# A change to a kernel

A Trainium2 kernel in Tile for eight cores. Each change is traced through the code before it is run; then its result is given, and at the end why.

## The inputs

From the reference program:

~~~python
D_MODEL = 2048
BATCH = 1
SEQ = 256
DEPTH = 1
GRID_W = 64
CTX_LEN = 256
RET_HEADS = 8
RET_DK = 128
RET_DV = 128
RET_CHUNK = 128
RET_W = RET_HEADS * RET_DV
MLA_HEADS = 8
MLA_Q_LORA = 512
MLA_KV_LORA = 256
MLA_NOPE = 128
MLA_ROPE = 64
MLA_DV = 128
MLA_W = MLA_HEADS * MLA_DV
Q_BLOCK = 128
MIX_W = RET_W + MLA_W
IN_SIZES = (RET_HEADS * RET_DK, RET_HEADS * RET_DK, RET_W, RET_W, MLA_Q_LORA, MLA_KV_LORA, MLA_ROPE)
IN_W = sum(IN_SIZES)
N_GROUPS = 4
EXPERTS_PER_GROUP = 8
TOP_K = 2
D_EXPERT = 512
ROPE_BASE = 10000.0
EPS = 1e-6
DEEPNORM_ALPHA = (2.0 * DEPTH) ** 0.25
DEEPNORM_BETA = (8.0 * DEPTH) ** -0.25
F32 = jnp.float32
kernel_name = 'hybrid_retention_mla_hmoe_diffusion_block'
~~~

The reference program's inputs, by name, type and shape, before any split over the cores:

~~~text
x: bfloat16 [1, 256, 2048]
c: bfloat16 [1, 2048]
ctx: bfloat16 [1, 256, 2048]
c_ctx: bfloat16 [2048]
w_ada: bfloat16 [1, 2048, 12288]
b_ada: bfloat16 [1, 12288]
w_in: bfloat16 [1, 2048, 4928]
ret_decay: bfloat16 [1, 2, 8]
ret_gn_w: bfloat16 [1, 1024]
mla_q_norm: bfloat16 [1, 512]
mla_kv_norm: bfloat16 [1, 256]
w_uq: bfloat16 [1, 512, 1536]
w_ukv: bfloat16 [1, 256, 2048]
w_o: bfloat16 [1, 2048, 2048]
ln1_w: bfloat16 [1, 2048]
ln1_b: bfloat16 [1, 2048]
router_group_w: bfloat16 [1, 2048, 4]
router_group_b: bfloat16 [1, 4]
router_expert_w: bfloat16 [1, 4, 2048, 8]
router_expert_b: bfloat16 [1, 4, 8]
expert_w_gate: bfloat16 [1, 4, 8, 2048, 512]
expert_w_up: bfloat16 [1, 4, 8, 2048, 512]
expert_w_down: bfloat16 [1, 4, 8, 512, 2048]
ln2_w: bfloat16 [1, 2048]
ln2_b: bfloat16 [1, 2048]
~~~

## The kernel

This version passes the check below. Parts that the changes do not touch are left out, as marked.

~~~python
import numpy as np
from concourse import mybir
from contextlib import ExitStack
import concourse.bass as bass
from concourse.kernels.custom_comms.mesh import (
    tile_mesh_allgather_device as allgather, tile_mesh_alltoall_device as alltoall)
G = [list(range(8))]
ALL = ("core_a", "core_b", "hbm")
BF, F16, F32 = mybir.dt.bfloat16, mybir.dt.float16, mybir.dt.float32
AF = mybir.ActivationFunctionType
OP = mybir.AluOpType
EPS = 1e-6
ALPHA = 2.0 ** 0.25
D = 2048
C = 64
RING = 20
RING2 = 6
def input_shard_spec():
    ex = (None, ("core_a", "core_b"), "hbm", None, None)
    return {
        "expert_w_gate": ex, "expert_w_up": ex, "expert_w_down": ex,
        "w_uq": (None, None, ALL), "w_ukv": (None, None, ALL),
        "ret_decay": (None, None, ALL), "ret_gn_w": (None, ALL),
    }
def rope_tables():
    pos = np.arange(256)
    rows, cols = pos // 64, pos % 64
    def table(width):
        half = width // 2
        fr = 10000.0 ** (-np.arange(0, half, 2, dtype=np.float32) / half)
        cs, sn = [], []
        for p in (rows, cols):
            a = p[:, None].astype(np.float32) * fr[None].astype(np.float32)
            cs += [np.cos(a)]
            sn += [np.sin(a)]
        return np.concatenate(cs, 1), np.concatenate(sn, 1)
# ... lines 37 to 40 left out
def kernel(tc, ins, outs):
    nc = tc.nc
    V, A, P, T, S = nc.vector, nc.scalar, nc.gpsimd, nc.tensor, nc.sync
    out = outs[0]
    pid = S.partition_id()
    pida = A.partition_id()
# ... lines 47 to 50 left out
    sumk = np.zeros((128, 64), np.float16)
    for th in range(2):
# ... lines 53 to 55 left out
    csel = np.zeros((32, 15, 128), np.float16)
# ... lines 57 to 63 left out
    c_sel = nc.inline_tensor(csel, name="c_sel")
    c_rope = nc.inline_tensor(rope_tables(), name="c_rope")
    with ExitStack() as top:
        sb = top.enter_context(tc.sbuf_pool(name="sb", bufs=1))
# ... lines 68 to 70 left out
        right = bass.opposite_side(nc.default_side)
        pa = pha.enter_context(tc.sbuf_pool(name="pa", bufs=1))
        p1 = phb.enter_context(tc.sbuf_pool(name="p1", bufs=1, side=right))
        def ps(dt=F32):
            return psp.tile([128, 512 if dt == F32 else 1024], dt, name="ps", tag="ps")
        bulk = []
        def load(o, i, ahead=3, after=None):
            ins_ = S.dma_start(out=o, in_=i)
            if len(bulk) >= ahead:
                tc.add_manual_dep(ins_.ins, bulk[-ahead].ins.name, mybir.DependencyInfo(
                    mybir.DependencyClass.Sync, mybir.DependencyReason.DATA), reason="pace")
            if after is not None:
                tc.add_manual_dep(ins_.ins, after.ins.name, mybir.DependencyInfo(
                    mybir.DependencyClass.Sync, mybir.DependencyReason.DATA), reason="behind the exchange")
            bulk.append(ins_)
            return ins_
        def load_ada(pool, part):
            ts = []
            for hf in range(2):
                t = (pool.tile([128, 8, 256], BF, name="ada%d%d" % (part, hf), offset=4096 * (1 + 2 * part + hf)) if pool is pa
                     else wtile([128, 8, 256]))
                src = ins["w_ada"][0, :, bass.ds(pid * 256 + 2048 * part, 256)].rearrange("(p k) c -> p k c", p=128)
                load(t[:], src[:, 8 * hf:8 * hf + 8, :])
                ts.append(t)
            return ts
        xc = pa.tile([64, 2048], BF, name="xc", offset=0)
        for i, nm in enumerate(("x", "ctx")):
            for th in range(2):
                (S if i == 0 else A).dma_start(out=xc[32 * i + 16 * th:32 * i + 16 * th + 16, :],
                            in_=ins[nm][0, bass.ds((pid if i == 0 else pida) * 16 + 128 * th, 16), :])
        cc = sb.tile([128, 2, 16], BF, name="cc")
        k16 = sb.tile([128, 512], F16, name="k16")
        S.dma_start(out=k16[:], in_=c_f16[:, :])
        A.dma_start(out=cc[:, 0, :], in_=ins["c"].rearrange("o (p k) -> p (o k)", p=128))
        A.dma_start(out=cc[:, 1, :], in_=ins["c_ctx"].rearrange("(p k) -> p k", p=128))
        ropec = p1.tile([128, 2, 192], F32, name="ropec")
        A.dma_start(out=ropec[:], in_=c_rope[:, :, :])
        sel = sb.tile([32, 15, 128], F16, name="csel")
        A.dma_start(out=sel[:], in_=c_sel[:, :, :])
        brow = sb.tile([6, 256], BF, name="brow")
        S.dma_start(out=brow[:], in_=ins["b_ada"][0].rearrange("(j c) -> j c", j=6)[:, bass.ds(pid * 256, 256)])
        id16, tri16, blk16, iota16 = k16[:, 0:128], k16[:, 128:256], k16[:, 256:384], k16[:, 384:448]
        sumk = k16[:, 448:512]
        ada01 = [load_ada(pa, 0), load_ada(pa, 1)]
        mhalf = sb.tile([128, 8], F32, name="mhalf")
        P.memset(mhalf[:], -0.5)
        dec = p1.tile([128, 2], BF, name="dec")
        P.dma_start(out=dec[:], in_=ins["ret_decay"].rearrange("a b c -> a (b c)").broadcast_to([128, 2]))
        nrm = p1.tile([128, 6], BF, name="nrm")
        P.dma_start(out=nrm[:, 0:4], in_=ins["mla_q_norm"][0].rearrange("(p k) -> p k", p=128))
        P.dma_start(out=nrm[:, 4:6], in_=ins["mla_kv_norm"][0].rearrange("(p k) -> p k", p=128))
        one16 = sb.tile([128, 128], F16, name="one16")
        P.memset(one16[:], 1.0)
        dmat = p1.tile([128, 512], F32, name="dmat")
        P.iota(dmat[:].rearrange("p (a b) -> p a b", a=2), pattern=[[-128, 2], [1, 256]], base=0, channel_multiplier=-1,
               allow_small_or_imprecise_dtypes=True)
        def rstd(o, var_eps, n):
            P.tensor_tensor(out=o, in0=var_eps, in1=mhalf[:o.shape[0], 0:n], op=OP.pow)
        KS = 128.0 ** -0.5
        dd, dm = [], []
        for sgn in (0, 1):
            a_ = p1.tile([128, 512], F32, name="dd%d" % sgn, tag="pe%d" % sgn)
            b_ = p1.tile([128, 512], F32, name="dm%d" % sgn)
# ... lines 134 to 137 left out
        lg = p1.tile([128, 6], F32, name="lg")
        V.scalar_tensor_tensor(out=lg[:, 0:2], in0=dec[:], scalar=-1.0, in1=dec[:], op0=OP.mult, op1=OP.min)
        A.activation(out=lg[:, 2:4], in_=lg[:, 0:2], func=AF.Exp)
        A.activation(out=lg[:, 2:4], in_=lg[:, 2:4], func=AF.Ln, bias=1.0)
        sc = pa.tile([128, 2, 16], F32, name="sc", offset=26784)
        sth = pa.tile([128, 2, 16], F32, name="sth", offset=26912)
        sh = sb.tile([128, 16, 2, 2], F16, name="sh")
        A.activation(out=sth[:], in_=cc[:], func=AF.Tanh, scale=0.5)
        st6 = pa.tile([64, 4, 6], F32, name="st6", offset=26624)
        for j in range(4):
            V.bn_stats(out=st6[:, j, :], in_=xc[:, 512 * j:512 * j + 512])
        mv = pa.tile([64, 4], F32, name="mv", offset=26752)
        V.bn_aggr(out=mv[:, 0:2], in_=st6[:])
        V.tensor_scalar(out=mv[:, 1:2], in0=mv[:, 1:2], scalar1=EPS, scalar2=None, op0=OP.add)
        rstd(mv[:, 2:3], mv[:, 1:2], 1)
        xn = pa.tile([64, 2048], F16, name="xn", offset=20480)
        xto = pa.tile([128, 16, 64], F16, name="xto", offset=24576)
# ... lines 155 to 166 left out
        xtg = pa.tile([128, 8, 16, 64], F16, name="xtg", offset=28672)
        V.scalar_tensor_tensor(out=sc[:], in0=sth[:], scalar=1.0, in1=cc[:], op0=OP.add, op1=OP.mult)
        V.tensor_scalar(out=sc[:], in0=sc[:], scalar1=0.5, scalar2=None, op0=OP.mult)
        V.tensor_copy(sh[:, :, 0, :].rearrange("p k s -> p s k"), sc[:])
        V.tensor_tensor(out=sh[:, :, 1, :].rearrange("p k s -> p s k"), in0=sc[:],
                        in1=sh[:, :, 0, :].rearrange("p k s -> p s k"), op=OP.subtract)
        V.tensor_scalar(out=lg[:, 0:2], in0=dec[:], scalar1=0.0, scalar2=None, op0=OP.min)
        V.tensor_tensor(out=lg[:, 0:2], in0=lg[:, 0:2], in1=lg[:, 2:4], op=OP.subtract)
        nlg = p1.tile([128, 4], F32, name="nlg")
        V.tensor_scalar(out=nlg[:, 0:1], in0=lg[:, 1:2], scalar1=-1.0, scalar2=None, op0=OP.mult)
        V.tensor_scalar(out=nlg[:, 2:4], in0=lg[:, 0:2], scalar1=256.0, scalar2=None, op0=OP.mult)
        dk = p1.tile([128, 4, 256], F32, name="dk")
        dkc, dkx = dk[:, 0:2].rearrange("p a b -> p (a b)"), dk[:, 2:4].rearrange("p a b -> p (a b)")
        A.activation(out=dd[0][:], in_=dd[0][:], func=AF.Exp, scale=lg[:, 0:1])
        A.activation(out=dd[1][:], in_=dd[1][:], func=AF.Exp, scale=nlg[:, 0:1])
        dtmp = p1.tile([128, 512], F32, name="dtmp")
        A.activation(out=dkc, in_=dmat[:], func=AF.Exp, scale=lg[:, 0:1], bias=nlg[:, 2:3])
        A.activation(out=dtmp[:], in_=dmat[:], func=AF.Exp, scale=nlg[:, 0:1], bias=nlg[:, 3:4])
        id32 = sb.tile([128, 128], F32, name="id32")
        blk32 = sb.tile([128, 128], F32, name="blk32")
# ... lines 187 to 191 left out
        bcol = sb.tile([128, 6, 2], F32, name="bcol")
        V.tensor_copy(bcol[:].rearrange("p j h -> p h j"), pb_[:, 0:12].rearrange("p (h j) -> p h j", h=2))
        wlx = pa.tile([128, 16, 104], BF, name="wlx", offset=45056)
        load(wlx[:], after=pin, i=ins["w_in"][0, :, bass.ds(pid * 104 + 4096, 104)].rearrange("(k p) c -> p k c", p=128))
        wlc = pa.tile([128, 16, 40], BF, name="wlc", offset=48384)
        load(wlc[:], ins["w_in"][0, :, bass.ds(pid * 40 + 4608, 40)].rearrange("(k p) c -> p k c", p=128))
        wuq = p1.tile([128, 4, 192], BF, name="wuq")
        load(wuq[:], ins["w_uq"][0].rearrange("(p k) c -> p k c", p=128))
        wukv = p1.tile([128, 2, 256], BF, name="wukv")
        load(wukv[:], ins["w_ukv"][0].rearrange("(p k) c -> p k c", p=128))
        def ada_mm(dst, ts, h, n):
            for k in range(16):
                T.matmul(out=dst, lhsT=ts[k // 8][:, k % 8, 128 * h:128 * h + 128],
                         rhs=sh[:, k, :, 0:n], start=k == 0, stop=k == 15)
        mo = pa.tile([128, 2, 2, 2], F32, name="mo", offset=27040)
# ... lines 207 to 216 left out
        modg = pa.tile([128, 8, 2, 2, 2], F32, name="modg", offset=50944)
        with tc.collective(replica_groups=G, shared_outs=[xtg[:], modg[:]], sems=2, stream="x") as cc_:
# ... lines 219 to 228 left out
        xa = sb.tile([128, 512], F32, name="xa")
        A.activation(out=xa[:], in_=px[:], func=AF.Copy, scale=ALPHA)
        win = pa.tile([128, 16, 512], BF, name="win", offset=53248)
        def load_win(hf, after):
            for j in range(4):
                load(after=after, o=win[:, 8 * hf:8 * hf + 8, 128 * j:128 * j + 128],
                     i=ins["w_in"][0, 1024 * hf:1024 * hf + 1024, bass.ds(pid * 128 + 1024 * j, 128)].rearrange(
                         "(k p) c -> p k c", p=128))
        load_win(0, mo_in)
        xm = pa.tile([128, 16, 2, 256], F16, name="xm", offset=69632)
# ... lines 239 to 248 left out
                    (V if e_ == "V" else P).tensor_scalar(out=o_, in0=i_, scalar1=scl, scalar2=shf, op0=OP.mult, op1=OP.add)
        rope = p1.tile([128, 2, 384], F32, name="rope")
        for th in range(2):
# ... lines 252 to 261 left out
        lat = pa.tile([128, 288], F32, name="lat", offset=49664)
# ... lines 263 to 268 left out
        for th in range(2):
            V.tensor_copy(lat[:, 104 * th:104 * th + 104], pl[th][:, 0:104])
            lat_in = A.copy(out=lat[:, 208 + 40 * th:248 + 40 * th], in_=pl[2 + th][:, 0:40])
        lx = p1.tile([128, 2, 832], F32, name="lx", tag="lx")
        lc = p1.tile([128, 2, 320], F32, name="lc")
        cnk = p1.tile([128, 2048], F32, name="cnk", tag="t8a")
        cn = cnk[:, 0:1024].rearrange("p (a b) -> p a b", a=2)
        kn = cnk[:, 1024:2048].rearrange("p (a b) -> p a b", a=4)
        ckt = p1.tile([128, 2, 2048], F16, name="ckt", tag="t8b")
        cnt = ckt[:, :, 0:1024].rearrange("p l (a b) -> p l a b", a=4)
        knt = ckt[:, :, 1024:2048].rearrange("p l (a b) -> p l a b", a=2)
        qp = p1.tile([128, 2, 64], F32, name="qp")
        kp = p1.tile([128, 2, 64], F32, name="kp")
        with tc.collective(replica_groups=G, shared_outs=[lx[:], lc[:]], sems=2, stream="l") as cc_:
# ... lines 283 to 288 left out
        def do_rope(dst, src, th, n, nh, c0, s0):
            w = 4 * nh
            ct = rope[:, th, c0:c0 + w].unsqueeze(1).broadcast_to([128, n, w])
            t1 = p1.tile([128, 256], F32, name="rp1")
            t2 = p1.tile([128, 256], F32, name="rp2")
# ... lines 294 to 302 left out
        nrmf = p1.tile([128, 6], F32, name="nrmf")
        A.copy(out=nrmf[:], in_=nrm[:])
        V.tensor_tensor(out=dkx, in0=dd[0][:], in1=dm[0][:], op=OP.mult)
        V.tensor_tensor(out=dd[1][:], in0=dd[1][:], in1=dm[1][:], op=OP.mult)
        V.tensor_tensor(out=dkx, in0=dkx, in1=dd[1][:], op=OP.add)
        V.tensor_tensor(out=dkc, in0=dkc, in1=dtmp[:], op=OP.add)
        V.tensor_scalar(out=dkc, in0=dkc, scalar1=KS, scalar2=None, op0=OP.mult)
        load_win(1, lat_in)
        gnw = p1.tile([128, 128], BF, name="gnw")
        S.dma_start(out=gnw[:], in_=ins["ret_gn_w"].broadcast_to([128, 128]))
        lrow = sb.tile([4, 4, 512], BF, name="lrow")
        for i, nm in enumerate(("ln1_w", "ln1_b", "ln2_w", "ln2_b")):
            S.dma_start(out=lrow[:, i, :], in_=ins[nm][0].rearrange("(q c) -> q c", q=4))
        rb = sb.tile([32, 36], BF, name="rb")
        S.dma_start(out=rb[:, 0:4], in_=ins["router_group_b"][0:1, :].broadcast_to([32, 4]))
        S.dma_start(out=rb[:, 4:36], in_=ins["router_expert_b"].rearrange("o g e -> o (g e)").broadcast_to([32, 32]))
        qkvg = [ps(), ps()]
        kvc = [ps(), ps()]
        def main_x(hf, th):
            for k in range(8 * hf, 8 * hf + 8):
                T.matmul(out=qkvg[th][:], lhsT=xm[:, k, 0, 128 * th:128 * th + 128], rhs=win[:, k, :],
                         start=k == 0, stop=k == 15)
        def main_c(hf, th):
            for k in range(8 * hf, 8 * hf + 8):
                T.matmul(out=kvc[th][:, 0:256], lhsT=xm[:, k, 1, 128 * th:128 * th + 128],
                         rhs=win[:, k, 128:384], start=k == 0, stop=k == 15)
        for th in range(2):
            main_x(0, th)
        for th in range(2):
            main_c(0, th)
        def do_rope(dst, src, ct, st, n, w):
            t1 = p1.tile([128, 256], F32, name="rp1")
            t2 = p1.tile([128, 256], F32, name="rp2")
            t1v = t1[:, 0:n * w].rearrange("p (n w) -> p n w", n=n)
            t2v = t2[:, 0:n * w].rearrange("p (n w) -> p n w", n=n)
            V.tensor_tensor(out=t1v, in0=src, in1=ct, op=OP.mult)
            f = w // 4
            for a in range(2):
                v = [x.rearrange("p n (h a f) -> p n h a f", h=2, a=2) for x in (t2v, src, st)]
                for i in range(n) if n * 2 > 4 else [slice(0, n)]:
                    V.tensor_tensor(out=v[0][:, i, :, a, :], in0=v[1][:, i, :, 1 - a, :], in1=v[2][:, i, :, a, :], op=OP.mult)
            V.tensor_tensor(out=dst, in0=t1v, in1=t2v, op=OP.add)
        ss = p1.tile([128, 6], F32, name="ss")
        junk = p1.tile([128, 512], F32, name="junk", tag="pe1")
        junk2 = p1.tile([128, 512], F32, name="junk2", tag="pe0")
# ... lines 348 to 355 left out
        V.tensor_scalar(out=ss[:, 0:2], in0=ss[:, 0:2], scalar1=1.0 / 512, scalar2=EPS, op0=OP.mult, op1=OP.add)
        rs = p1.tile([128, 6], F32, name="rs")
        rstd(rs[:, 0:2], ss[:, 0:2], 2)
        do_rope(kp[:], lx[:, :, 768:832], rope[:, :, 256:320], rope[:, :, 320:384], 2, 64)
        V.tensor_scalar(out=ss[:, 2:6], in0=ss[:, 2:6], scalar1=1.0 / 256, scalar2=EPS, op0=OP.mult, op1=OP.add)
# ... lines 361 to 372 left out
        def wtile(shape):
            o = order[slot[0]]
            pool, o = (ring, o) if o < RING else (rings[0], o - RING)
            t = pool.tile(shape, BF, name="ew%d" % slot[0], offset=4096 * o)
            slot[0] += 1
            return t
        rings = []
        ada25 = [load_ada(ring, j) for j in (2, 3, 4)]
        wo = p1.tile([128, 2, 2048], BF, name="wo")
        for j in range(2):
            load(wo[:, j, :], ins["w_o"][0, bass.ds(pid * 128 + 1024 * j, 128), :])
        ada25.append(load_ada(ring, 5))
        rwg = sb.tile([128, 4, 4, 4], BF, name="rwg")
        rwe = sb.tile([128, 4, 4, 4, 8], BF, name="rwe")
        load(rwg[:], ins["router_group_w"][0].rearrange("(q p j) g -> p q j g", q=4, p=128))
        for g in range(4):
            load(rwe[:, g], ins["router_expert_w"][0, g].rearrange("(q p j) e -> p q j e", q=4, p=128))
        def mod_cols(j, ts):
            p_ = ps()
            for h in range(2):
                ada_mm(p_[:, 2 * h:2 * h + 2].unsqueeze(2), ts, h, 1)
            c_ = sb.tile([128, 2], F32, name="mc%d" % j)
            pv_ = p_[:, 0:4].rearrange("p (h l) -> p h l", h=2)
            V.tensor_tensor(out=c_[:], in0=pv_[:, :, 0], in1=bcol[:, j], op=OP.add)
            if j == 4:
                V.scalar_tensor_tensor(out=c_[:], in0=c_[:], scalar=1.0, in1=pv_[:, :, 1], op0=OP.add, op1=OP.add)
            else:
                V.tensor_tensor(out=c_[:], in0=c_[:], in1=pv_[:, :, 1], op=OP.add)
            return c_
        mrg2 = sb.tile([8, 1, 256], F32, name="mrg2")
        mrg345 = sb.tile([8, 3, 256], F32, name="mrg345")
        def mod_rows(cols, name):
            n = len(cols)
            mrow = (p1.tile([1, 1024], F32, name=name, tag="lx") if n > 1 else sb.tile([1, 256], F32, name=name))
# ... lines 407 to 416 left out
        def spread(row, name):
            p_ = ps()
            for b in range(2):
                T.matmul(out=p_[:, 256 * b:256 * b + 256], lhsT=sel8[:, b], rhs=row, start=True, stop=True)
            t = sb.tile([128, 512], F32, name=name)
            A.copy(out=t[:], in_=p_[:])
            return t[:]
        def spread_ln(i):
            pw_ = ps()
            T.matmul(out=pw_[:], lhsT=sel[0:4, 4], rhs=lrow[:, i], start=True, stop=True)
            t = sb.tile([128, 512], BF, name="lnw%d" % i)
            A.copy(out=t[:], in_=pw_[:])
            lnw.append(t)
        lnw = []
        sel8 = sb.tile([8, 10, 128], F32, name="sel8")
        V.tensor_copy(sel8[:], sel[0:8, 5:15])
        def split(dst, src, w):
            A.activation(out=dst[:, 0], in_=src, func=AF.Copy, scale=w)
            V.scalar_tensor_tensor(out=dst[:, 1], in0=src, scalar=w, in1=dst[:, 0], op0=OP.mult, op1=OP.subtract)
        for k2 in range(2):
            pc = ps()
# ... lines 438 to 444 left out
        kpt = p1.tile([64, 512], F32, name="kpt")
        for th in range(2):
# ... lines 447 to 454 left out
        A.copy(out=kpt[:], in_=ppk[:64])
        main_x(1, 0)
        pqp = ps()
        for th in range(2):
# ... lines 459 to 463 left out
        qn = p1.tile([128, 256], F32, name="qn")
# ... lines 465 to 469 left out
        kno = p1.tile([128, 512], F32, name="kno")
# ... lines 471 to 474 left out
        A.copy(out=kno[:], in_=pkn[:])
        main_x(1, 1)
        ppe = ps()
        qpt = p1.tile([64, 256], F32, name="qpt")
        for th in range(2):
            T.transpose(out=ppe[:64, 128 * th:128 * th + 128], in_=qp[:, th], identity=id32[:])
        V.tensor_copy(qpt[:], ppe[:64, 0:256])
        qk = p1.tile([128, 2, 2, 128], F16, name="qk")
        kc = p1.tile([128, 2, 128], F16, name="kc")
        vv = p1.tile([128, 4, 128], F16, name="vv")
        sg = p1.tile([128, 2, 128], F32, name="sg")
        tg = p1.tile([128, 2, 128], F32, name="tg")
        def rope_main(th):
            A.copy(out=vv[:, 2 + th, :], in_=qkvg[th][:, 256:384])
            A.activation(out=tg[:, th], in_=qkvg[th][:, 384:512], func=AF.Tanh, scale=0.5)
            do_rope(qk[:, th], qkvg[th][:, 0:256].rearrange("p (n w) -> p n w", n=2),
                    rope[:, th, 0:128].unsqueeze(1).broadcast_to([128, 2, 128]),
                    rope[:, th, 128:256].unsqueeze(1).broadcast_to([128, 2, 128]), 2, 128)
        rope_main(0)
        pp = p1.tile([128, 2, 512], F16, name="pp")
        SCL = 192.0 ** -0.5
        psc = [ps(), ps()]
        mxs, pes = [], []
        def scores(th):
            T.matmul(out=psc[th][:], lhsT=qn[:, 128 * th:128 * th + 128], rhs=kno[:], start=True, stop=False)
            T.matmul(out=psc[th][:], lhsT=qpt[:, 128 * th:128 * th + 128], rhs=kpt[:], start=False, stop=True)
            mx = p1.tile([128, 8], F32, name="mx", tag="mx%d" % th)
            V.tensor_reduce(out=mx[:, 0:1], in_=psc[th][:], axis=mybir.AxisListType.X, op=OP.max)
            V.tensor_scalar(out=mx[:, 1:2], in0=mx[:, 0:1], scalar1=-SCL, scalar2=None, op0=OP.mult)
            pe_ = p1.tile([128, 512], F32, name="pe_", tag="pe%d" % th)
            A.activation(out=pe_[:], in_=psc[th][:], func=AF.Exp, scale=SCL, bias=mx[:, 1:2], accum_out=mx[:, 2:3])
            mxs.append(mx)
            pes.append(pe_)
# ... lines 508 to 510 left out
        for th in range(2):
# ... lines 512 to 514 left out
        for th in range(2):
# ... lines 516 to 518 left out
        for th in range(2):
            T.transpose(out=pq[:, 128 * th:128 * th + 128], in_=qk[:, th, 0, :], identity=id16)
            T.transpose(out=pq[:, 512 + 128 * th:640 + 128 * th], in_=qk[:, th, 1, :], identity=id16)
        for th in range(2):
            T.transpose(out=pq[:, 256 + 128 * th:384 + 128 * th], in_=kc[:, th, :], identity=id16)
        qkt = p1.tile([128, 768], F16, name="qkt")
        A.copy(out=qkt[:], in_=pq[:, 0:768])
        vm = p1.tile([128, 4, 128], F16, name="vm")
# ... lines 527 to 531 left out
        A.copy(out=vm[:].rearrange("p a b -> p (a b)"), in_=pv[:])
        ppt = ps(F16)
        pt_s = p1.tile([128, 4, 256], F16, name="pt_s")
        for th in range(2):
# ... lines 536 to 538 left out
        at = p1.tile([128, 4, 256], F16, name="at")
# ... lines 540 to 546 left out
        A.copy(out=pt_s[:].rearrange("p a b -> p (a b)"), in_=ppt[:])
        for th in range(2):
# ... lines 549 to 551 left out
        for th in range(2):
# ... lines 553 to 555 left out
        mixT = p1.tile([128, 2, 256], F16, name="mixT")
# ... lines 557 to 559 left out
        A.copy(out=mixT[:, 1], in_=pat[:, 0:256])
        ret = p1.tile([128, 2, 128], F16, name="ret")
        m2 = p1.tile([128, 2, 4], F32, name="m2")
        on = p1.tile([128, 2, 128], F32, name="on")
        for th in range(2):
            s6 = p1.tile([128, 6], F32, name="s6", tag="s6%d" % th)
            V.bn_stats(out=s6[:], in_=po[:, 128 * th:128 * th + 128])
            V.bn_aggr(out=m2[:, th, 0:2], in_=s6[:])
        V.tensor_scalar(out=m2[:, :, 2], in0=m2[:, :, 1], scalar1=EPS, scalar2=None, op0=OP.add)
        rstd(m2[:, :, 3], m2[:, :, 2], 2)
        for th in range(2):
            V.scalar_tensor_tensor(out=on[:, th], in0=po[:, 128 * th:128 * th + 128], scalar=m2[:, th, 0:1], in1=sg[:, th],
                                   op0=OP.subtract, op1=OP.mult)
        for th in range(2):
# ... lines 574 to 576 left out
        for th in range(2):
# ... lines 578 to 580 left out
        part = p1.tile([128, 4, 2, 512], F16, name="part", tag="t8a")
# ... lines 582 to 591 left out
        recv = p1.tile([128, 8, 512], F16, name="recv", tag="t8b")
        with tc.collective(replica_groups=G, shared_outs=[mr2[1][:], recv[:], mrg345[:]], sems=3, stream="wo") as cc_:
# ... lines 594 to 599 left out
            mr = mod_rows(mcols, "mr")
            i3 = cc_.remote_dma_broadcast_einops(mr[1][:].rearrange("r j c -> r (j c)"), mr[0],
                                                 remote_sem=cc_.sems[2], repeat="R p f -> S (R p) f")
            cc_.wait_inc(cc_.sems[1], i2, acquire=[recv[:]])
            cc_.wait_inc(cc_.sems[2], i3, acquire=[mr[1][:]])
        gate1 = spread(mr2[1][:, 0], "gate1")
        spread_ln(0)
        spread_ln(1)
        mix = ps()
        for r in range(8):
            T.matmul(out=mix[:], lhsT=id16, rhs=recv[:, r], start=r == 0, stop=r == 7)
        shift2, scale2 = spread(mr[1][:, 0], "shift2"), spread(mr[1][:, 1], "scale2")
        phb.close()
        p2 = ph2.enter_context(tc.sbuf_pool(name="p2", bufs=1, side=right, reuse_waits="tile"))
        rings.append(ph2.enter_context(tc.sbuf_pool(name="ring2", bufs=1, side=right, reuse_waits="tile")))
        chunks = {}
        for e in range(4):
            for gu, nm in enumerate(("expert_w_gate", "expert_w_up")):
                for c4 in range(4):
                    w = wtile([128, 4, 512])
                    load(w[:], ins[nm][0, 0, e, 512 * c4:512 * c4 + 512].rearrange("(k p) f -> p k f", p=128))
                    chunks[e, gu, c4] = w
            for c4 in range(4):
                if e == 3:
                    w = wtile([128, 4, 512])
                    load(w[:], ins["expert_w_down"][0, 0, e, :, 512 * c4:512 * c4 + 512].rearrange("(k p) f -> p k f", p=128))
                else:
                    w = wtile([128, 2048])
                    load(w[:], ins["expert_w_down"][0, 0, e, 128 * c4:128 * c4 + 128])
                chunks[e, 2, c4] = w
        rwf = p2.tile([128, 4, 4, 36], F32, name="rwf")
        V.tensor_copy(rwf[:, :, :, 0:4], rwg[:])
        for g in range(4):
            V.tensor_copy(rwf[:, :, :, 4 + 8 * g:12 + 8 * g], rwe[:, g])
        ida = p2.tile([128, 128], F32, name="ida")
        V.tensor_scalar(out=ida[:], in0=id32[:], scalar1=ALPHA, scalar2=None, op0=OP.mult)
        def norm_stats(u):
            s6 = p2.tile([128, 6], F32, name="ls6", tag="ls6")
            m = p2.tile([128, 8], F32, name="lm", tag="lm")
# ... lines 639 to 648 left out
        def affine_norm(dst, u, w, b):
            mu, rs_ = norm_stats(u)
            tmp = p2.tile([128, 512], F32, name="tmp", tag="tmp")
            V.scalar_tensor_tensor(out=tmp[:], in0=u, scalar=mu, in1=w, op0=OP.subtract, op1=OP.mult)
            V.scalar_tensor_tensor(out=dst, in0=tmp[:], scalar=rs_, in1=b, op0=OP.mult, op1=OP.add)
        u = p2.tile([128, 512], F32, name="u")
        h = p2.tile([128, 512], F32, name="h")
        V.tensor_tensor(out=u[:], in0=mix[:], in1=gate1, op=OP.mult)
        V.tensor_tensor(out=u[:], in0=u[:], in1=xa[:], op=OP.add)
        affine_norm(h[:], u[:], lnw[0][:], lnw[1][:])
        t32 = p2.tile([128, 512], F32, name="t32")
        t16 = p2.tile([128, 512], F16, name="t16")
        affine_norm(t32[:], h[:], scale2, shift2)
        V.tensor_copy(t16[:], t32[:])
        tg_ = p2.tile([128, 4, 2, 512], F16, name="tgath", tag="q8a")
        allgather(tc, tg_[:].rearrange("p q h c -> p (q h) c"), t16[:], "R (a tl) c -> S (R tl) a c",
                  sizes={"tl": 16}, replica_groups=G, stream="tg")
        ptt = ps()
        for j in range(4):
            T.transpose(out=ptt[:, 128 * j:128 * j + 128], in_=t32[:].rearrange("p (f j) -> p j f", j=4)[:, j], identity=id32[:])
        ttT = p2.tile([128, 4, 128], F32, name="ttT")
        A.copy(out=ttT[:].rearrange("p j q -> p (j q)"), in_=ptt[:])
        plg = ps()
        for q in range(4):
# ... lines 673 to 675 left out
        lgt = p2.tile([32, 36], F32, name="lgt")
        V.tensor_tensor(out=lgt[:], in0=plg[:32, 0:36], in1=rb[:], op=OP.add)
        rt = p2.tile([32, 16], F32, name="rt")
        oh = p2.tile([32, 2, 4], F32, name="oh")
        em = p2.tile([32, 4, 8], F32, name="em")
        ex = p2.tile([32, 32], F32, name="ex")
        s2 = p2.tile([32, 32], F32, name="s2")
        gt = p2.tile([32, 32], F32, name="gt")
        emf = em[:].rearrange("p g e -> p (g e)")
        X = mybir.AxisListType.X
        V.tensor_reduce(out=rt[:, 0:1], in_=lgt[:, 0:4], axis=X, op=OP.max, negate=True)
        V.tensor_scalar(out=oh[:, 0], in0=lgt[:, 0:4], scalar1=rt[:, 0:1], scalar2=0.0, op0=OP.add, op1=OP.is_equal)
        A.activation(out=rt[:, 4:8], in_=lgt[:, 0:4], func=AF.Exp, bias=rt[:, 0:1], accum_out=rt[:, 1:2])
        V.tensor_scalar(out=oh[:, 1], in0=oh[:, 0], scalar1=-1.0, scalar2=1e30, op0=OP.add, op1=OP.mult)
        V.tensor_tensor(out=em[:], in0=lgt[:, 4:36].rearrange("p (g e) -> p g e", g=4),
                        in1=oh[:, 0].unsqueeze(2).broadcast_to([32, 4, 8]), op=OP.mult)
        V.tensor_tensor(out=em[:], in0=em[:], in1=oh[:, 1].unsqueeze(2).broadcast_to([32, 4, 8]), op=OP.add)
        V.max(out=rt[:, 8:16], in_=emf)
        V.tensor_scalar(out=ex[:], in0=emf, scalar1=rt[:, 8:9], scalar2=None, op0=OP.subtract)
        A.activation(out=ex[:], in_=ex[:], func=AF.Exp)
        V.tensor_scalar(out=s2[:], in0=emf, scalar1=rt[:, 9:10], scalar2=None, op0=OP.is_ge)
        V.scalar_tensor_tensor(out=s2[:], in0=ex[:], scalar=1.0, in1=s2[:], op0=OP.mult, op1=OP.mult, accum_out=rt[:, 2:3])
        V.tensor_tensor(out=rt[:, 2:3], in0=rt[:, 2:3], in1=rt[:, 1:2], op=OP.mult)
        V.reciprocal(out=rt[:, 3:4], in_=rt[:, 2:3])
        V.tensor_scalar(out=gt[:], in0=s2[:], scalar1=rt[:, 3:4], scalar2=None, op0=OP.mult)
        gx = p2.tile([128, 2, 4], F32, name="gx")
# ... lines 702 to 704 left out
        mk = p2.tile([128, 8], F16, name="mk")
# ... lines 706 to 710 left out
        pos = p2.tile([128, 8], F32, name="pos")
        V.tensor_scalar(out=pos[:], in0=mk[:], scalar1=-1024.0, scalar2=1024.0, op0=OP.mult, op1=OP.add)
        V.tensor_tensor(out=pos[:], in0=pos[:], in1=ppos[:, 0:8], op=OP.add)
        selt = p2.tile([128, 8, 64], F16, name="sel")
        selg = p2.tile([128, 8, 64], F16, name="selg")
# ... lines 716 to 718 left out
        tsel = p2.tile([128, 16, 256], F16, name="tsel", tag="q8b")
# ... lines 720 to 732 left out
        sgt = p2.tile([128, 2, 2, 128], F16, name="sgt")
# ... lines 734 to 738 left out
        ysel = p2.tile([128, 2, 2048], F16, name="ysel")
        ypart = p2.tile([128, 2, 4, 512], F16, name="ypart")
        recv2 = p2.tile([128, 4, 2, 512], F16, name="recv2", tag="q8b")
        def down(e, n, hid):
            py = ps()
            o64 = slice(64 * (e % 2), 64 * (e % 2) + 64)
            for ft in range(4):
                rhs = chunks[e, 2, n][:, ft, :] if e == 3 else chunks[e, 2, ft][:, 512 * n:512 * n + 512]
                T.matmul(out=py[o64, :], lhsT=hid[:, ft, :], rhs=rhs, start=ft == 0, stop=ft == 3)
            A.copy(out=ysel[o64, e // 2, 512 * n:512 * n + 512], in_=py[o64, :])
        for e in range(4):
            pgu = ps()
            for gu in range(2):
                for ft in range(4):
                    o_ = pgu[:, 256 * gu + 64 * ft:256 * gu + 64 * ft + 64]
                    for k in range(16):
                        T.matmul(out=o_, lhsT=chunks[e, gu, k // 4][:, k % 4, 128 * ft:128 * ft + 128],
                                 rhs=tsel[:, k, 64 * e:64 * e + 64], start=k == 0, stop=k == 15)
            th_ = p2.tile([128, 256], F32, name="th_", tag="th_")
            A.activation(out=th_[:], in_=pgu[:, 0:256], func=AF.Tanh, scale=0.5)
            V.scalar_tensor_tensor(out=th_[:], in0=th_[:], scalar=1.0, in1=pgu[:, 0:256], op0=OP.add, op1=OP.mult)
            hid = p2.tile([128, 4, 64], F16, name="hid", tag="hid%d" % (e % 2))
            V.scalar_tensor_tensor(out=hid[:].rearrange("p a b -> p (a b)"), in0=th_[:], scalar=0.5,
                                   in1=pgu[:, 256:512], op0=OP.mult, op1=OP.mult)
            if e < 3:
                for n in range(4):
                    down(e, n, hid)
                if e == 1:
                    g2b = p2.tile([128, 4, 512], F32, name="g2b")
                    for q in range(4):
                        pg2 = ps()
                        for b in range(2):
                            T.matmul(out=pg2[:, 256 * b:256 * b + 256], lhsT=sel8[:, 2 + 2 * q + b], rhs=mr[1][:, 2], start=True, stop=True)
                        A.copy(out=g2b[:, q], in_=pg2[:])
                continue
            acc = ps()
            T.matmul(out=acc[:], lhsT=ida[:], rhs=h[:], start=True, stop=False, skip_group_check=True)
            def combine(n):
                for th in range(2):
                    py = ps()
                    for pr_ in range(2):
                        T.matmul(out=py[:], lhsT=sgt[:, pr_, th], rhs=ysel[:, pr_, 512 * n:512 * n + 512],
                                 start=pr_ == 0, stop=pr_ == 1)
                    V.tensor_tensor(out=ypart[:, th, n], in0=py[:], in1=g2b[:, n], op=OP.mult)
                alltoall(tc, recv2[:, n], ypart[:, :, n], "R (S tl) th c -> S (R tl) th c", sizes={"tl": 16},
                         replica_groups=G, stream="y%d" % n)
            def ysum(n):
                for th in range(2):
                    T.matmul(out=acc[32 * n:32 * n + 32, :], lhsT=sumk[:, 32 * th:32 * th + 32],
                             rhs=recv2[:, n, th], start=False, stop=th == 1, skip_group_check=True, tile_position=(0, 32 * n))
            down(e, 0, hid)
            for n in range(4):
                if n < 3:
                    down(e, n + 1, hid)
                combine(n)
                if n > 1:
                    ysum(n - 2)
            ysum(2)
            ysum(3)
        ob = p2.tile([128, 512], BF, name="ob")
        og = p2.tile([128, 4, 2, 512], BF, name="og", tag="q8a")
        ogv = og[:].rearrange("p q h c -> p (q h) c")
        mu, rs_ = norm_stats(acc[:])
        tmp = p2.tile([128, 512], F32, name="tmp", tag="tmp")
        with tc.collective(replica_groups=G, shared_outs=[og[:]], sems=2, stream="og") as cc_:
# ... lines 804 to 822 left out
~~~

## The check

Each version is built for the chip and then run in the instruction-level simulator with its race detector on. The run must end, and the outputs must be finite and agree with the reference within bounds. A version can fail by a data race, a semaphore race, a deadlock, NaN or inf, wrong values, a read of memory that it has not written, or a refusal by the build. The simulator fills memory that was never written with NaN and refuses most reads of bytes that still belong to an earlier tile. Tile gives a tile its slot at its first write; tiles of one tag take their slots in the order in which the code first writes them, while other ready work may be reordered; a deadlock over slots is found when the kernel is built.

## Change 1, to the kernel above

~~~diff
--- before.py
+++ after.py
@@ -15,6 +15,7 @@
 C = 64
 RING = 20
 RING2 = 6
+HOLD = 16
 def input_shard_spec():
     ex = (None, ("core_a", "core_b"), "hbm", None, None)
     return {
@@ -73,6 +74,10 @@
         p1 = phb.enter_context(tc.sbuf_pool(name="p1", bufs=1, side=right))
         def ps(dt=F32):
             return psp.tile([128, 512 if dt == F32 else 1024], dt, name="ps", tag="ps")
+        def warm(n):
+            for _ in range(n):
+                w_ = ps()
+                T.matmul(out=w_[:], lhsT=id16, rhs=k16[:, 0:512], start=True, stop=True)
         bulk = []
         def load(o, i, ahead=3, after=None):
             ins_ = S.dma_start(out=o, in_=i)
@@ -94,24 +99,23 @@
                 ts.append(t)
             return ts
         xc = pa.tile([64, 2048], BF, name="xc", offset=0)
+        cc = sb.tile([128, 2, 16], BF, name="cc")
+        k16 = sb.tile([128, 512], F16, name="k16")
+        sel = sb.tile([32, 15, 128], F16, name="csel")
+        ropec = p1.tile([128, 2, 192], F32, name="ropec")
+        brow = sb.tile([6, 256], BF, name="brow")
         for i, nm in enumerate(("x", "ctx")):
             for th in range(2):
-                (S if i == 0 else A).dma_start(out=xc[32 * i + 16 * th:32 * i + 16 * th + 16, :],
-                            in_=ins[nm][0, bass.ds((pid if i == 0 else pida) * 16 + 128 * th, 16), :])
-        cc = sb.tile([128, 2, 16], BF, name="cc")
-        k16 = sb.tile([128, 512], F16, name="k16")
+                A.dma_start(out=xc[32 * i + 16 * th:32 * i + 16 * th + 16, :],
+                            in_=ins[nm][0, bass.ds(pida * 16 + 128 * th, 16), :])
+        ada01 = [load_ada(pa, 0)]
+        S.dma_start(out=cc[:, 0, :], in_=ins["c"].rearrange("o (p k) -> p (o k)", p=128))
+        S.dma_start(out=cc[:, 1, :], in_=ins["c_ctx"].rearrange("(p k) -> p k", p=128))
         S.dma_start(out=k16[:], in_=c_f16[:, :])
-        A.dma_start(out=cc[:, 0, :], in_=ins["c"].rearrange("o (p k) -> p (o k)", p=128))
-        A.dma_start(out=cc[:, 1, :], in_=ins["c_ctx"].rearrange("(p k) -> p k", p=128))
-        ropec = p1.tile([128, 2, 192], F32, name="ropec")
-        A.dma_start(out=ropec[:], in_=c_rope[:, :, :])
-        sel = sb.tile([32, 15, 128], F16, name="csel")
-        A.dma_start(out=sel[:], in_=c_sel[:, :, :])
-        brow = sb.tile([6, 256], BF, name="brow")
+        ada01.append(load_ada(pa, 1))
         S.dma_start(out=brow[:], in_=ins["b_ada"][0].rearrange("(j c) -> j c", j=6)[:, bass.ds(pid * 256, 256)])
         id16, tri16, blk16, iota16 = k16[:, 0:128], k16[:, 128:256], k16[:, 256:384], k16[:, 384:448]
         sumk = k16[:, 448:512]
-        ada01 = [load_ada(pa, 0), load_ada(pa, 1)]
         mhalf = sb.tile([128, 8], F32, name="mhalf")
         P.memset(mhalf[:], -0.5)
         dec = p1.tile([128, 2], BF, name="dec")
@@ -119,6 +123,8 @@
         nrm = p1.tile([128, 6], BF, name="nrm")
         P.dma_start(out=nrm[:, 0:4], in_=ins["mla_q_norm"][0].rearrange("(p k) -> p k", p=128))
         P.dma_start(out=nrm[:, 4:6], in_=ins["mla_kv_norm"][0].rearrange("(p k) -> p k", p=128))
+        P.dma_start(out=sel[:], in_=c_sel[:, :, :])
+        P.dma_start(out=ropec[:], in_=c_rope[:, :, :])
         one16 = sb.tile([128, 128], F16, name="one16")
         P.memset(one16[:], 1.0)
         dmat = p1.tile([128, 512], F32, name="dmat")
@@ -308,14 +314,6 @@
         V.tensor_tensor(out=dkc, in0=dkc, in1=dtmp[:], op=OP.add)
         V.tensor_scalar(out=dkc, in0=dkc, scalar1=KS, scalar2=None, op0=OP.mult)
         load_win(1, lat_in)
-        gnw = p1.tile([128, 128], BF, name="gnw")
-        S.dma_start(out=gnw[:], in_=ins["ret_gn_w"].broadcast_to([128, 128]))
-        lrow = sb.tile([4, 4, 512], BF, name="lrow")
-        for i, nm in enumerate(("ln1_w", "ln1_b", "ln2_w", "ln2_b")):
-            S.dma_start(out=lrow[:, i, :], in_=ins[nm][0].rearrange("(q c) -> q c", q=4))
-        rb = sb.tile([32, 36], BF, name="rb")
-        S.dma_start(out=rb[:, 0:4], in_=ins["router_group_b"][0:1, :].broadcast_to([32, 4]))
-        S.dma_start(out=rb[:, 4:36], in_=ins["router_expert_b"].rearrange("o g e -> o (g e)").broadcast_to([32, 32]))
         qkvg = [ps(), ps()]
         kvc = [ps(), ps()]
         def main_x(hf, th):
@@ -382,11 +380,19 @@
         for j in range(2):
             load(wo[:, j, :], ins["w_o"][0, bass.ds(pid * 128 + 1024 * j, 128), :])
         ada25.append(load_ada(ring, 5))
+        gnw = p1.tile([128, 128], BF, name="gnw")
+        S.dma_start(out=gnw[:], in_=ins["ret_gn_w"].broadcast_to([128, 128]))
+        lrow = sb.tile([4, 4, 512], BF, name="lrow")
+        for i, nm in enumerate(("ln1_w", "ln1_b", "ln2_w", "ln2_b")):
+            S.dma_start(out=lrow[:, i, :], in_=ins[nm][0].rearrange("(q c) -> q c", q=4))
+        rb = sb.tile([32, 36], BF, name="rb")
+        S.dma_start(out=rb[:, 0:4], in_=ins["router_group_b"][0:1, :].broadcast_to([32, 4]))
+        S.dma_start(out=rb[:, 4:36], in_=ins["router_expert_b"].rearrange("o g e -> o (g e)").broadcast_to([32, 32]))
         rwg = sb.tile([128, 4, 4, 4], BF, name="rwg")
         rwe = sb.tile([128, 4, 4, 4, 8], BF, name="rwe")
-        load(rwg[:], ins["router_group_w"][0].rearrange("(q p j) g -> p q j g", q=4, p=128))
+        S.dma_start(out=rwg[:], in_=ins["router_group_w"][0].rearrange("(q p j) g -> p q j g", q=4, p=128))
         for g in range(4):
-            load(rwe[:, g], ins["router_expert_w"][0, g].rearrange("(q p j) e -> p q j e", q=4, p=128))
+            S.dma_start(out=rwe[:, g], in_=ins["router_expert_w"][0, g].rearrange("(q p j) e -> p q j e", q=4, p=128))
         def mod_cols(j, ts):
             p_ = ps()
             for h in range(2):
@@ -602,6 +608,7 @@
                                                  remote_sem=cc_.sems[2], repeat="R p f -> S (R p) f")
             cc_.wait_inc(cc_.sems[1], i2, acquire=[recv[:]])
             cc_.wait_inc(cc_.sems[2], i3, acquire=[mr[1][:]])
+        warm(4)
         gate1 = spread(mr2[1][:, 0], "gate1")
         spread_ln(0)
         spread_ln(1)
@@ -609,24 +616,45 @@
         for r in range(8):
             T.matmul(out=mix[:], lhsT=id16, rhs=recv[:, r], start=r == 0, stop=r == 7)
         shift2, scale2 = spread(mr[1][:, 0], "shift2"), spread(mr[1][:, 1], "scale2")
+        g2h = sb.tile([8, 2, 256], F16, name="g2h")
+        A.copy(out=g2h[:, 0], in_=mr[1][:, 2])
+        P.tensor_tensor(out=g2h[:, 1], in0=mr[1][:, 2], in1=g2h[:, 0], op=OP.subtract)
+        g2b = sb.tile([128, 4, 512], F32, name="g2b")
+        def spread_gate2(q):
+            pg2 = ps()
+            for b in range(2):
+                for l in range(2):
+                    T.matmul(out=pg2[:, 256 * b:256 * b + 256], lhsT=sel[0:8, 7 + 2 * q + b], rhs=g2h[:, l],
+                             start=l == 0, stop=l == 1)
+            A.copy(out=g2b[:, q], in_=pg2[:])
+        for q in range(3):
+            spread_gate2(q)
         phb.close()
         p2 = ph2.enter_context(tc.sbuf_pool(name="p2", bufs=1, side=right, reuse_waits="tile"))
         rings.append(ph2.enter_context(tc.sbuf_pool(name="ring2", bufs=1, side=right, reuse_waits="tile")))
         chunks = {}
-        for e in range(4):
-            for gu, nm in enumerate(("expert_w_gate", "expert_w_up")):
-                for c4 in range(4):
-                    w = wtile([128, 4, 512])
-                    load(w[:], ins[nm][0, 0, e, 512 * c4:512 * c4 + 512].rearrange("(k p) f -> p k f", p=128))
-                    chunks[e, gu, c4] = w
-            for c4 in range(4):
-                if e == 3:
-                    w = wtile([128, 4, 512])
-                    load(w[:], ins["expert_w_down"][0, 0, e, :, 512 * c4:512 * c4 + 512].rearrange("(k p) f -> p k f", p=128))
-                else:
-                    w = wtile([128, 2048])
-                    load(w[:], ins["expert_w_down"][0, 0, e, 128 * c4:128 * c4 + 128])
-                chunks[e, 2, c4] = w
+        def weights():
+            for kind, e in (("gu", 0), ("gu", 1), ("d", 0), ("gu", 2), ("d", 1), ("gu", 3), ("d", 2), ("d", 3)):
+                for gu, nm in enumerate(("expert_w_gate", "expert_w_up") if kind == "gu" else ()):
+                    for c4 in range(4):
+                        w = wtile([128, 4, 512])
+                        load(w[:], ins[nm][0, 0, e, 512 * c4:512 * c4 + 512].rearrange("(k p) f -> p k f", p=128))
+                        chunks[e, gu, c4] = w
+                        yield
+                for c4 in range(4 if kind == "d" else 0):
+                    if e == 3:
+                        w = wtile([128, 4, 512])
+                        load(w[:], ins["expert_w_down"][0, 0, e, :, 512 * c4:512 * c4 + 512].rearrange("(k p) f -> p k f", p=128))
+                    else:
+                        w = wtile([128, 2048])
+                        load(w[:], ins["expert_w_down"][0, 0, e, 128 * c4:128 * c4 + 128])
+                    chunks[e, 2, c4] = w
+                    yield
+        stream = weights()
+        def fetch(n):
+            for _, _ in zip(range(n), stream):
+                pass
+        fetch(HOLD)
         rwf = p2.tile([128, 4, 4, 36], F32, name="rwf")
         V.tensor_copy(rwf[:, :, :, 0:4], rwg[:])
         for g in range(4):
@@ -656,16 +684,24 @@
         V.tensor_tensor(out=u[:], in0=mix[:], in1=gate1, op=OP.mult)
         V.tensor_tensor(out=u[:], in0=u[:], in1=xa[:], op=OP.add)
         affine_norm(h[:], u[:], lnw[0][:], lnw[1][:])
+        spread_gate2(3)
+        warm(3)
         t32 = p2.tile([128, 512], F32, name="t32")
         t16 = p2.tile([128, 512], F16, name="t16")
         affine_norm(t32[:], h[:], scale2, shift2)
-        V.tensor_copy(t16[:], t32[:])
+        warm(4)
+        t16i = V.tensor_copy(t16[:], t32[:])
+        w0 = len(bulk)
+        fetch(48)
+        tc.add_manual_dep(bulk[w0].ins, t16i.ins.name, mybir.DependencyInfo(
+            mybir.DependencyClass.Sync, mybir.DependencyReason.DATA), reason="behind the exchange")
         tg_ = p2.tile([128, 4, 2, 512], F16, name="tgath", tag="q8a")
         allgather(tc, tg_[:].rearrange("p q h c -> p (q h) c"), t16[:], "R (a tl) c -> S (R tl) a c",
                   sizes={"tl": 16}, replica_groups=G, stream="tg")
         ptt = ps()
         for j in range(4):
             T.transpose(out=ptt[:, 128 * j:128 * j + 128], in_=t32[:].rearrange("p (f j) -> p j f", j=4)[:, j], identity=id32[:])
+        warm(1)
         ttT = p2.tile([128, 4, 128], F32, name="ttT")
         A.copy(out=ttT[:].rearrange("p j q -> p (j q)"), in_=ptt[:])
         plg = ps()
@@ -673,6 +709,7 @@
             for j in range(4):
                 T.matmul(out=plg[:32, 0:36], lhsT=ttT[:, j, 32 * q:32 * q + 32],
                          rhs=rwf[:, q, j, :], start=q == 0 and j == 0, stop=q == 3 and j == 3)
+        warm(18)
         lgt = p2.tile([32, 36], F32, name="lgt")
         V.tensor_tensor(out=lgt[:], in0=plg[:32, 0:36], in1=rb[:], op=OP.add)
         rt = p2.tile([32, 16], F32, name="rt")
@@ -746,7 +783,8 @@
                 rhs = chunks[e, 2, n][:, ft, :] if e == 3 else chunks[e, 2, ft][:, 512 * n:512 * n + 512]
                 T.matmul(out=py[o64, :], lhsT=hid[:, ft, :], rhs=rhs, start=ft == 0, stop=ft == 3)
             A.copy(out=ysel[o64, e // 2, 512 * n:512 * n + 512], in_=py[o64, :])
-        for e in range(4):
+        hids = {}
+        def gate_up(e):
             pgu = ps()
             for gu in range(2):
                 for ft in range(4):
@@ -754,47 +792,44 @@
                     for k in range(16):
                         T.matmul(out=o_, lhsT=chunks[e, gu, k // 4][:, k % 4, 128 * ft:128 * ft + 128],
                                  rhs=tsel[:, k, 64 * e:64 * e + 64], start=k == 0, stop=k == 15)
-            th_ = p2.tile([128, 256], F32, name="th_", tag="th_")
-            A.activation(out=th_[:], in_=pgu[:, 0:256], func=AF.Tanh, scale=0.5)
+                if gu == 0:
+                    th_ = p2.tile([128, 256], F32, name="th_", tag="th_")
+                    A.activation(out=th_[:], in_=pgu[:, 0:256], func=AF.Tanh, scale=0.5)
             V.scalar_tensor_tensor(out=th_[:], in0=th_[:], scalar=1.0, in1=pgu[:, 0:256], op0=OP.add, op1=OP.mult)
             hid = p2.tile([128, 4, 64], F16, name="hid", tag="hid%d" % (e % 2))
             V.scalar_tensor_tensor(out=hid[:].rearrange("p a b -> p (a b)"), in0=th_[:], scalar=0.5,
                                    in1=pgu[:, 256:512], op0=OP.mult, op1=OP.mult)
-            if e < 3:
-                for n in range(4):
-                    down(e, n, hid)
-                if e == 1:
-                    g2b = p2.tile([128, 4, 512], F32, name="g2b")
-                    for q in range(4):
-                        pg2 = ps()
-                        for b in range(2):
-                            T.matmul(out=pg2[:, 256 * b:256 * b + 256], lhsT=sel8[:, 2 + 2 * q + b], rhs=mr[1][:, 2], start=True, stop=True)
-                        A.copy(out=g2b[:, q], in_=pg2[:])
-                continue
-            acc = ps()
-            T.matmul(out=acc[:], lhsT=ida[:], rhs=h[:], start=True, stop=False, skip_group_check=True)
-            def combine(n):
-                for th in range(2):
-                    py = ps()
-                    for pr_ in range(2):
-                        T.matmul(out=py[:], lhsT=sgt[:, pr_, th], rhs=ysel[:, pr_, 512 * n:512 * n + 512],
-                                 start=pr_ == 0, stop=pr_ == 1)
-                    V.tensor_tensor(out=ypart[:, th, n], in0=py[:], in1=g2b[:, n], op=OP.mult)
-                alltoall(tc, recv2[:, n], ypart[:, :, n], "R (S tl) th c -> S (R tl) th c", sizes={"tl": 16},
-                         replica_groups=G, stream="y%d" % n)
-            def ysum(n):
-                for th in range(2):
-                    T.matmul(out=acc[32 * n:32 * n + 32, :], lhsT=sumk[:, 32 * th:32 * th + 32],
-                             rhs=recv2[:, n, th], start=False, stop=th == 1, skip_group_check=True, tile_position=(0, 32 * n))
-            down(e, 0, hid)
+            hids[e] = hid
+        gate_up(0)
+        for e in range(3):
+            gate_up(e + 1)
             for n in range(4):
-                if n < 3:
-                    down(e, n + 1, hid)
-                combine(n)
-                if n > 1:
-                    ysum(n - 2)
-            ysum(2)
-            ysum(3)
+                down(e, n, hids[e])
+        e, hid = 3, hids[3]
+        acc = ps()
+        T.matmul(out=acc[:], lhsT=ida[:], rhs=h[:], start=True, stop=False, skip_group_check=True)
+        def combine(n):
+            for th in range(2):
+                py = ps()
+                for pr_ in range(2):
+                    T.matmul(out=py[:], lhsT=sgt[:, pr_, th], rhs=ysel[:, pr_, 512 * n:512 * n + 512],
+                             start=pr_ == 0, stop=pr_ == 1)
+                V.tensor_tensor(out=ypart[:, th, n], in0=py[:], in1=g2b[:, n], op=OP.mult)
+            alltoall(tc, recv2[:, n], ypart[:, :, n], "R (S tl) th c -> S (R tl) th c", sizes={"tl": 16},
+                     replica_groups=G, stream="y%d" % n)
+        def ysum(n):
+            for th in range(2):
+                T.matmul(out=acc[32 * n:32 * n + 32, :], lhsT=sumk[:, 32 * th:32 * th + 32],
+                         rhs=recv2[:, n, th], start=False, stop=th == 1, skip_group_check=True, tile_position=(0, 32 * n))
+        down(e, 0, hid)
+        for n in range(4):
+            if n < 3:
+                down(e, n + 1, hid)
+            combine(n)
+            if n > 1:
+                ysum(n - 2)
+        ysum(2)
+        ysum(3)
         ob = p2.tile([128, 512], BF, name="ob")
         og = p2.tile([128, 4, 2, 512], BF, name="og", tag="q8a")
         ogv = og[:].rearrange("p q h c -> p (q h) c")
~~~

### Trace

1. The diff, in order.
- `HOLD = 16`; `warm(n)`: tag `ps`, one matmul each, reads `id16` and `k16`.
- Start-up loads: both `xc` halves move to A, `cc` to S, `sel` and `ropec` to P, and `ada01` is split.
- `gnw`, `lrow`, `rb` load later; `rwg`, `rwe` leave `bulk`.
- `g2h` [8,2,256] F16 is new in `sb`; `g2b` [128,4,512] F32 moves from `p2` to `sb`; `spread_gate2` replaces the fp32 product.
- Weights become a generator, fetched 16 and then 32, with a new order and one manual dependency on `t16i`.
- `warm(4)`, `warm(3)`, `warm(4)`, `warm(1)`, `warm(18)` are added.
- `gate_up(e+1)` now precedes `down(e)`; `th_` is produced between the two halves.

2. Start-up writers. `xc` rows are 0-15, 16-31, 32-47, 48-63, all through A with `pida`, so the offset register belongs to the issuing engine. `id16` is bound after `k16` is written and before any `warm` call. `sel` and `ropec` are written on P in trace order before `sel8`, `rope` and the spreads read them. Their dtypes match their constants, and P is legal. Closed.

3. Later small loads. `gnw` serves the retention output, `lrow` serves `spread_ln(0)`, `rb` serves `lgt`; all printed readers follow the new places. `rwg` and `rwe` are read by `rwf` after their five DMAs. Pacing is lost, but Tile still records the data dependence. Closed.

4. `spread_gate2`. Old: `sel8[:, 2 + 2*q + b]`, with `sel8` copied from `sel[0:8, 5:15]`. New: `sel[0:8, 7 + 2*q + b]`. For q=0, b=0 both are column 7; for q=1, b=1 both are 10; for q=3, b=1 both are 14, the last of 15. Layer 0 of `g2h` is the F16 rounding and layer 1 the remainder, written by A and P before the matmuls. P touches only SBUF. Precision is about two F16 words, finite and close.

5. Does the second `start` harm the first half? Group b=0 runs l=0 start, l=1 stop, then b=1 starts in the same bank. The Trainium skill's PSUM page states that `first_mm` clears bits over the bank, not data. Group 0 is already complete, so its values stay.

6. `mr[1]` for `g2h`. It is `mrg345`, in `sb`, acquired by `wait_inc(cc_.sems[2], i3, ...)` before A reads it. Row 2 is the old row. `spread_gate2(3)` comes after `phb.close()`, but `g2h`, `g2b` and `sel` are all in `sb`. Closed.

7. PSUM slots under `warm`. Each `w_` is written once and can be released after its matmul. During `warm(18)`, `plg` waits only for V's `lgt` add, which needs `rb`. During `warm(3)` and `warm(4)`, `mix` waits only for V. No release of an older `ps` tile depends on a warm matmul, so no slot cycle appears. `k16` is written over all 512 columns, so operands are finite.

8. Weight stream. Trips: gu0 8, gu1 8, d0 4, gu2 8, d1 4, gu3 8, d2 4, d3 4, total 48. The first fetch takes 16 (gu0, gu1); `fetch(48)` takes the other 32. With eight `ada25` tiles the first fetch reaches tile 24. Consumption is gate_up 0, 1, down 0, gate_up 2, down 1, gate_up 3, down 2, down 3: the same order. Does a reuse wait for a later reader? The fill of `order` is left out, but load and use order agree as before, and both tile shapes hold 4096 bytes. In the first fetch `zip(range(n), stream)` takes no item extra, since the range ends first.

9. Manual dependency. `w0 = len(bulk)` is 16 loads into the stream, so `bulk[w0]` is the first d0 load. It waits on `t16i`, which depends on `mix` and norms, never on d0. `bulk[w0+3]` waits on `bulk[w0]` by pacing. No cycle.

10. Expert loop. `hid` tags: gate_up(2) reuses `hid0` after down(0); gate_up(3) reuses `hid1` after down(1). A's Tanh reads `pgu[:, 0:256]` while PE next writes columns 256-511 of the same bank; Tile's bank tracker orders accesses of two engines within one tensor. `ysel` is complete for experts 0-2 before `combine`, and down(3, n) precedes each combine.

11. Space. `sb` is open throughout, so its growth of 1024 + 8192 = 9216 bytes is also paid while `pa` and `p1` are open. `pa` ends at `xm`: 69632 + 16384 = 86016.
- `sb`: cc 64, k16 1024, csel 3840, brow 512, mhalf 32, one16 256, sh 128, id32 and blk32 1024, bcol 48, xa 2048, lrow 4096, rb 72, rwg 128, rwe 1024, mc 32, mrg2 1024, mrg345 3072, one-row `mod_rows` tile 1024, sel8 5120, gate1/shift2/scale2 6144, lnw 4 × 1024 = 4096. Total 34808; with growth 44024.
- Only `spread_ln(0)` and `(1)` are printed; `lrow` also holds ln2, whose calls would lie in lines left out.

12. `p1`: ropec 1536, dec and nrm 16, dmat 2048, pe0/pe1 4096, dm 4096, lg and nlg 40, dk 4096, dtmp 2048, wuq 1536, wukv 1024, rope 3072, lx 6656, lc 2560, t8a/t8b 16384, qp/kp 1024, rp1/rp2 2048, nrmf/ss/rs 72, gnw 256, wo 8192, kpt 2048, qn 1024, kno 2048, qpt 1024, qk 1024, kc 512, vv 1024, sg/tg 2048, pp 2048, mx 64, qkt 1536, vm 1024, pt_s/at 4096, mixT 1024, ret 512, m2 32, on 1024, s6 48. Total 82960.

13. Sum: 44024 + 86016 + 82960 = 213000 bytes. Rounding small tiles to 32 bytes adds about 250, giving about 213250. The Trainium skill's SBUF page leaves roughly 224 - 16 = 208 KiB, 212992 bytes. Before the change the same sum was about 204034, which fits. The p2 phase is no larger than before apart from `g2h`, since `g2b` merely moved. Without the two unprinted `lnw` tiles the sum would be about 211200; a tile in other left-out lines could add to it.

14. Weighing. Order, values, semaphores and slots close: the riskiest access there, the Tanh beside the up-projection writes, closes by bank tracking. What remains is the growth of `sb` under two full pools, slightly beyond the limit if the pools add up. It would be met at build, before anything runs. The margin is a few hundred bytes and rests on two tiles not printed, so the forecast is a refusal for space, held with moderate confidence.

Verdict before the run: the build refuses it (chance of passing: 46 in 100).

### Result

The version was refused by the build.

~~~text
ValueError: Not enough space for pool "p1" with 81.125 kb per partition, max_allocated=0 in MemoryType.SB. There was 80.71875 kb per partition left
Pool allocated at kernel.py:74
~~~

## Trying a fix

Steps 11 to 14 found it: `g2h` and `g2b` add 9216 bytes to `sb`. The message has `p1` needing 81.125 kb against 80.71875 kb left, 416 bytes short. `spread_gate2` reads `sel`, so printed readers use only two `sel8` columns; dropping the other eight frees 4096 bytes.

~~~diff
--- before.py
+++ after.py
@@ -435,6 +435,6 @@
             lnw.append(t)
         lnw = []
-        sel8 = sb.tile([8, 10, 128], F32, name="sel8")
-        V.tensor_copy(sel8[:], sel[0:8, 5:15])
+        sel8 = sb.tile([8, 2, 128], F32, name="sel8")
+        V.tensor_copy(sel8[:], sel[0:8, 5:7])
         def split(dst, src, w):
             A.activation(out=dst[:, 0], in_=src, func=AF.Copy, scale=w)
~~~

`sel8` shrinks from 5120 to 1024 bytes, so `p1` should fit with 3680 bytes to spare. `spread` keeps its columns 0 and 1. In the later phase `sb` and `p2` together end 3072 bytes below the version before the change. The risks are a left-out reader of `sel8` columns 2 to 9, and a second fault in the weight ring, the new engine order or the warm matmuls that the refusal hid. Steps 7 to 10 make these unlikely. Chance of passing: 83 in 100.

The patched version passed the check.

The pass confirms that the freed space lets `p1` fit, and that no second fault showed in the ring, the engine order or the warm matmuls; the patched version was not run on a chip. That no left-out line reads `sel8` columns 2 to 9 was a guess, which the pass bears out. The patch cures the fault for the check, adds no order and gives up only columns that the change had left unused.

## Why change 1 failed

The deciding rule is that pools open together must fit the per-partition space; the build enforces it, as the message shows, and the Trainium skill's SBUF page gives about 208 KiB usable. Before the change `g2b` was a `p2` tile and shared the period after `phb.close()`, so it never counted beside `p1`. Without the growth of `sb`, `p1` would have fitted with 8800 bytes spare. The move of `g2b` alone, 8192 bytes, would have left 608; the new tile `g2h`, 1024 bytes, takes the sum over the limit by 416.

On a chip. The build refuses this version, so no program exists and nothing reaches a chip.

The trace in hindsight. The forecast of a refusal was right, for the real cause. Steps 11 to 13 decided it. The step 12 sum of 82960 is correct before padding; padding each tile to a multiple of 32 bytes adds 112 and gives the message's figure. The message's 80.71875 kb, 82656 bytes, and the 130176 outside `p1` from step 11 after padding make 212832, about 208 KiB. Step 11 rested on two unprinted `lnw` tiles, 2048 bytes; the result makes them likely. Step 1 is false in "both `xc` halves move to A": the `ctx` half was already issued on A, only `x` moves. The first build stopped before running, so it tested nothing of order, values or slots; the patched version keeps those lines apart from the width of `sel8`, and its pass bears out the conclusions of steps 2 to 10 that no such fault was present.

To carry over. When a change adds a tile under a tag of its own and without `offset=` to a pool, or moves such a tile into a pool that stays open longer, add its padded bytes (times `bufs`) to every phase the longer-lived pool spans, and compare the fullest phase with the per-partition limit in bytes.
